# A change to a kernel

A Trainium2 kernel in raw Bass. Each change is traced through the code before it is run; then its result is given, and at the end why.

## The inputs

From the reference program:

~~~python
D_MODEL = 1024
BATCH = 1
SEQ = 512
DEPTH = 1
MEM_LEN = 256
ATT_HEADS = 16
ATT_KV_HEADS = 4
ATT_HEAD_DIM = 64
WINDOW = 128
HG_HEADS = 8
HG_DK = 128
HG_DV = D_MODEL // HG_HEADS
HG_CHUNK = 64
X_HEADS = 4
X_HEAD_DIM = D_MODEL // X_HEADS
N_GROUPS = 4
EXPERTS_PER_GROUP = 8
N_EXPERTS = N_GROUPS * EXPERTS_PER_GROUP
TOP_K = 2
EXPERT_FF = 512
EPS = 1e-6
NEG_BIG = -1e30
F_FLOOR = 1e-30
ATT_Q = ATT_HEADS * ATT_HEAD_DIM
ATT_KV = ATT_KV_HEADS * ATT_HEAD_DIM
HG_K = HG_HEADS * HG_DK
HG_V = HG_HEADS * HG_DV
IN_WIDTHS = (ATT_Q, ATT_KV, ATT_KV, HG_K, HG_K, HG_V, HG_V, D_MODEL, D_MODEL)
P_IN = ATT_Q + 2 * ATT_KV + 2 * HG_K + 2 * HG_V + 2 * D_MODEL
kernel_name = "hybrid_swa_sink_hgrn2_gated_merge_hier_moe"
_drawn_inputs = setup_inputs
def setup_inputs(seed: int = 0) -> dict:
    key = jax.random.key(seed)
    ks = jax.random.split(key, 20)
    n = jax.random.normal
    D = D_MODEL
    return {
        "x": n(ks[0], (BATCH, SEQ, D), jnp.float32),
        "mem": n(ks[1], (BATCH, MEM_LEN, D), jnp.float32),
        "mix_norm": 1.0 + 0.05 * n(ks[2], (DEPTH, D), jnp.float32),
        "w_in": n(ks[3], (DEPTH, D, P_IN), jnp.float32) * D ** -0.5,
        "b_in": 0.02 * n(ks[4], (DEPTH, P_IN), jnp.float32),
        "attn_sinks": 0.5 * n(ks[5], (DEPTH, ATT_HEADS), jnp.float32),
        "hg_lb_logits": 0.5 * n(ks[6], (DEPTH, HG_K), jnp.float32),
        "hg_out_norm": 1.0 + 0.05 * n(ks[7], (DEPTH, HG_DV), jnp.float32),
        "w_out": n(ks[8], (DEPTH, D, D), jnp.float32) * D ** -0.5,
        "cross_norm": 1.0 + 0.05 * n(ks[9], (DEPTH, D), jnp.float32),
        "mem_norm": 1.0 + 0.05 * n(ks[10], (D,), jnp.float32),
        "w_cq": n(ks[11], (DEPTH, D, D), jnp.float32) * D ** -0.5,
        "w_ckv": n(ks[12], (DEPTH, D, 2 * D), jnp.float32) * D ** -0.5,
        "w_co": n(ks[13], (DEPTH, D, D), jnp.float32) * D ** -0.5,
        "ffn_norm": 1.0 + 0.05 * n(ks[14], (DEPTH, D), jnp.float32),
        "w_router": n(ks[15], (DEPTH, D, N_GROUPS + N_EXPERTS), jnp.float32) * D ** -0.5,
        "b_router": 0.01 * n(ks[16], (DEPTH, N_GROUPS + N_EXPERTS), jnp.float32),
        "w_gate_up": n(ks[17], (DEPTH, N_EXPERTS, D, 2 * EXPERT_FF), jnp.float32) * D ** -0.5,
        "w_down": n(ks[18], (DEPTH, N_EXPERTS, EXPERT_FF, D), jnp.float32) * EXPERT_FF ** -0.5,
        "final_norm": 1.0 + 0.05 * n(ks[19], (D,), jnp.float32),
    }
def setup_inputs(seed=0):
    import zlib
    import numpy as np
    out = dict(_drawn_inputs(seed))
    spreads = {}
    factors = {'attn_sinks': 8.0,
     'cross_norm': 3.005,
     'mem_norm': 2.872,
     'ffn_norm': 2.717,
     'b_router': 6.891}
    for name, (base, spread) in spreads.items():
        noise = np.random.default_rng([zlib.crc32(name.encode()), seed]).standard_normal(out[name].shape)
        drawn = base * np.exp(spread * noise) if base else spread * noise
        out[name] = __import__('jax').numpy.asarray(drawn.astype(out[name].dtype))
    for name, factor in factors.items():
        out[name] = (out[name] * factor).astype(out[name].dtype)
    return out
~~~

## The kernel

This version passes the check below. Parts that the changes do not touch are left out, as marked.

~~~python
import numpy as np
import concourse.bass as bass
from concourse import mybir
from concourse.alu_op_type import AluOpType as ALU
from contextlib import ExitStack
F32 = mybir.dt.float32
I32 = mybir.dt.int32
U32 = mybir.dt.uint32
ACT = mybir.ActivationFunctionType
AX = mybir.AxisListType
P = 128
SEQ, D, MEM = 512, 1024, 256
NT, MT, KC = SEQ // P, MEM // P, D // P
HEADS, KVH, HD = 16, 4, 64
# ... lines 15 to 19 left out
ATT_SCALE, X_SCALE = HD ** -0.5, XD ** -0.5
# ... lines 21 to 26 left out
class Steps:
    def __init__(self, eng, sem, turn=0, per=0):
        self.eng, self.sem, self.base, self.per, self.n = eng, sem, turn * per, per, 0
    def did(self, ins):
        self.n += 1
        ins.then_inc(self.sem, 1)
    def sync(self):
        self.eng.wait_ge(self.sem, self.base + self.n)
    def link(self, ins):
        self.did(ins)
        self.sync()
    def close(self):
        assert self.n == self.per, f"{self.n} steps in a turn, not {self.per}"
class Order:
    def __init__(self, eng):
        self.eng, self.last = eng, None
    def ended(self, sem, value):
        self.last = (sem, value)
# ... lines 45 to 48 left out
def build_kernel(nc, x, mem, mix_norm, w_in, b_in, attn_sinks, hg_lb_logits, hg_out_norm, w_out, cross_norm,
                 mem_norm, w_cq, w_ckv, w_co, ffn_norm, w_router, b_router, w_gate_up, w_down, final_norm, out):
    with ExitStack() as whole:
        def sb(name, shape, dt=F32, ctx=whole):
            return ctx.enter_context(nc.sbuf_tensor(name, shape, dt))
        psum = [whole.enter_context(nc.psum_tensor(f"bank{i}", [P, 512], F32)) for i in range(8)]
        ident = sb("ident", [P, P])
# ... lines 56 to 63 left out
        bias_in, g_mix, g_mem, g_cross, g_ffn, lb_in, gn_hg = (
            cols[:, a:b] for a, b in ((0, 60), (60, 68), (68, 76), (76, 84), (84, 92), (92, 100), (100, 101)))
        x_rows = sb("x_rows", [P, NT, D])
# ... lines 67 to 78 left out
        weights_landed = {n: [whole.enter_context(nc.semaphore(f"{n}_landed{i}")) for i in range(WB)]
# ... lines 80 to 87 left out
        mem_t = sb("mem_t", [P, KC, MEM], ctx=front_scope)
# ... lines 89 to 113 left out
def setup_phase(nc, psum, v):
    g = v
    with ExitStack() as ctx:
        def sb(name, shape, dt=F32):
            return ctx.enter_context(nc.sbuf_tensor(name, shape, dt))
        def sem(name):
            return ctx.enter_context(nc.semaphore(name))
        x_t = sb("x_first", [P, KC, SEQ])
        k_mem, mem_t, h_mix, ring = g["k_mem"], g["mem_t"], g["h_mix"], g["ring"]
        x_rows = g["x_rows"]
        mem_rows = sb("mem_rows", [P, MT, D])
        squares = sb("squares", [P, D])
        diag = sb("diag", [P, NT, P])
        rstd = sb("rstd", [P, SEQ])
        ss, ln, r, a = (sb(n, [P, MT + NT]) for n in ("ss_0", "ln_0", "r_0", "a_0"))
# ... lines 129 to 133 left out
        g_mix, g_mem, lb_in = g["g_mix"], g["g_mem"], g["lb_in"]
# ... lines 135 to 137 left out
        tr_x, tr_mem, x_got, mem_got = sem("tr_x"), sem("tr_mem"), sem("x_got"), sem("mem_got")
        squared, rooted, spread, spread_mm = sem("squared"), sem("rooted"), sem("diag_set"), sem("rstd_spread")
        lb_exp, steps, h_done = sem("lb_exp"), sem("setup_steps"), sem("h_mix_set")
        mm_done, evac = sem("block_mm"), sem("block_read")
        ident, ones = g["ident"], g["ones"]
        mem_cols, x_cols = slice(0, MT), slice(MT, MT + NT)
        block = ctx.enter_context(nc.Block())
# ... lines 145 to 148 left out
                     row(92, 100, g["hg_lb_logits"][0]), row(100, 101, g["hg_out_norm"][0])]
        wide_loads = [(sinks[:], g["attn_sinks"][0].partition_broadcast(P)),
                      (v_bias[:], g["b_in"][0, C_VA:C_QH].partition_broadcast(P)),
                      (g["router_b"][:], g["b_router"][0].partition_broadcast(P)),
                      (g["i_bias"], g["b_in"][0, C_IH:C_OG].partition_broadcast(P))]
        BLOCKS = KC + 4
        @block.sync
        def _(sp):
            def weights(n):
                src = columns(g["w_ckv"], n) if n < KC else columns(g["w_in"], n - KC, C_KA)
                if n >= 4:
                    sp.wait_ge(mm_done, n - 3)
                sp.dma_start(ring[:, n % 4], src).then_inc(g["ring_landed"][n % 4], 16)
            sp.dma_start(mem_rows[:], g["mem"][0].rearrange("(n p) d -> p n d", p=P)).then_inc(mem_landed, 16)
            weights(0)
            sp.dma_start(x_rows[:], g["x"][0].rearrange("(n p) d -> p n d", p=P)).then_inc(x_landed, 16)
            for n in range(1, BLOCKS):
                weights(n)
            sp.wait_ge(x_got, KC)
            sp.dma_start(g["x_kept"], x_t[:]).then_inc(x_spilled, 16)
            for q, c in enumerate((C_FH, C_QH, C_IH, C_QA, C_OG, C_GA, C_GH)):
                sp.dma_start(g["slot_at"][q], columns(g["w_in"], 0, c)).then_inc(g["win_landed"][q], 16)
            sp.wait_ge(x_spilled, 16)
        @block.scalar
        def _(act):
# ... lines 174 to 179 left out
            def root(rows, n, cols, before):
                for t in range(n):
# ... lines 182 to 184 left out
                    act.activation(squares[:], rows[:, t], ACT.Square, scale=D ** -0.5,
                                   accum_out=ss[:, c:c + 1]).then_inc(squared, 1)
                act.wait_ge(squared, before + n)
                act.activation(ln[:, cols], ss[:, cols], ACT.Ln, bias=g["eps"][:, 0:1]).then_inc(rooted, 1)
                act.wait_ge(rooted, 1 if before == 0 else 3)
                act.activation(r[:, cols], ln[:, cols], ACT.Exp, scale=-0.5).then_inc(rooted, 1)
            act.wait_ge(mem_landed, 16)
            root(mem_rows, MT, mem_cols, 0)
            act.wait_ge(steps, 2)
# ... lines 194 to 196 left out
            for k in range(KC):
                act.wait_ge(tr_x, k + 1)
                act.activation(x_t[:, k], psum[4 + k % 2][:], ACT.Copy).then_inc(x_got, 1)
        @block.gpsimd
        def _(pool):
# ... lines 202 to 223 left out
            for l in range(LEVELS):
# ... lines 225 to 229 left out
                st.did(pool.affine_select(out=lm, in_=lm, compare_op=ALU.is_ge, fill=0.0, base=h - 1,
                                          pattern=[[2 * h, 64 // h], [0, h]], channel_multiplier=-1))
        @block.tensor
        def _(pe):
            def weights_in(n):
                pe.wait_ge(g["ring_landed"][n % 4], 16 * (n // 4 + 1))
                if n >= 4:
                    pe.wait_ge(evac, n - 3)
# ... lines 238 to 243 stand in the diff
            def spread_rstd(tiles, value):
                pe.wait_ge(spread, value)
                for t in range(tiles):
                    mm = pe.matmul(psum[6][:, t * P:(t + 1) * P], ones[:], diag[:, t], start=True, stop=True)
                mm.then_inc(spread_mm, 1)
            pe.wait_ge(const, 9)
            pe.wait_ge(mem_landed, 16)
            for k in range(KC):
                for t in range(MT):
                    c = k % 2 * MEM + t * P
                    mm = pe.transpose(psum[k // 2][:, c:c + P], mem_rows[:, t, k * P:(k + 1) * P], ident[:])
                mm.then_inc(tr_mem, 1)
# ... lines 256 to 262 stand in the diff
            for k in range(KC):
                if k >= 2:
                    pe.wait_ge(x_got, k - 1)
                for t in range(NT):
                    mm = pe.transpose(psum[4 + k % 2][:, t * P:(t + 1) * P], x_rows[:, t, k * P:(k + 1) * P], ident[:])
# ... lines 268 to 285 left out
        def _(dve):
# ... lines 287 to 290 left out
            def root(tiles, cols, first):
                dve.wait_ge(rooted, 2 if first == 0 else 4)
                newton(dve, st, r[:, cols], a[:, cols], ss[:, cols], g["eps"][:, 0:1])
                for t in range(tiles):
                    last = dve.tensor_scalar(diag[:, t], ident[:], r[:, first + t:first + t + 1], None, ALU.mult)
                last.then_inc(spread, 1)
            root(MT, mem_cols, 0)
            dve.wait_ge(spread_mm, 1)
            st.link(dve.tensor_scalar(rstd[:, 0:MEM], psum[6][:, 0:MEM], 1.0, None, ALU.mult))
            for k in range(KC):
                dve.wait_ge(tr_mem, k + 1)
                c = k % 2 * MEM
                dve.scalar_tensor_tensor(mem_t[:, k], psum[k // 2][:, c:c + MEM], g_mem[:, k:k + 1],
                                         rstd[:, 0:MEM], ALU.mult, ALU.mult).then_inc(mem_got, 1)
            dve.wait_ge(lb_exp, 1)
            st.link(dve.reciprocal(lb[:], lb_e[:]))
            st.link(dve.tensor_tensor(lb_e[:], lb_e[:], lb[:], ALU.mult))
            st.link(dve.tensor_tensor(lb[:], lb_e[:], lb_e[:], ALU.subtract))
            pk, b = g["pack"], g["bias_in"]
            for c, col in enumerate((C_FH, C_QH, C_OG, C_GA, C_GH)):
                st.did(dve.tensor_scalar(pk[:, :, c], b[:, col // P:col // P + NJ], -1.0, None, ALU.mult))
            for c, col in enumerate((C_QH, C_QA, C_OG)):
                st.did(dve.tensor_copy(pk[:, :, 5 + c], b[:, col // P:col // P + NJ]))
            st.did(dve.tensor_copy(pk[:, :, 8], lb[:]))
# ... lines 315 to 318 left out
            def keys_out(n):
                dve.wait_ge(mm_done, n + 1)
                dve.tensor_scalar(k_mem[:, n, :], psum[n % 4][:, 0:MEM], 1.0, None, ALU.mult).then_inc(evac, 1)
# ... lines 322 to 331 left out
            for q in range(2):
                n = KC + q
                dve.wait_ge(mm_done, n + 1)
                for u in range(2):
                    src = slice(u * HD, (u + 1) * HD)
                    for half in range(2):
                        last = dve.tensor_scalar(g["k_dup"][half * HD:(half + 1) * HD, 2 * q + u], psum[n % 4][src, :],
                                                 b[src, C_KA // P + q:C_KA // P + q + 1], None, ALU.add)
                last.then_inc(evac, 1)
# ... lines 341 to 346 left out
def mixer_phase(nc, psum, g):
    ident, eps = g["ident"], g["eps"]
    with ExitStack() as ctx:
        def sb(name, shape, dt=F32, c=ctx):
            return c.enter_context(nc.sbuf_tensor(name, shape, dt))
        mix = g["mix"]
        with ExitStack() as inner:
            def t2(name, shape=(P, SEQ)):
                return [sb(f"{name}{i}", list(shape), c=inner) for i in range(2)]
            def sem(name):
                return inner.enter_context(nc.semaphore(name))
            ring = g["slot_at"]
            now = t2("now", (P, 12))
            qh, kh, bb, qa, gg, ga = (t2(n) for n in ("qh", "kh", "bb", "qa", "gg", "ga"))
# ... lines 361 to 385 left out
            q_ready, v_ready, qa_ready, og_ready = sem("q_ready"), sem("v_ready"), sem("qa_ready"), sem("og_ready")
            e_used = sem("e_used")
# ... lines 388 to 395 left out
            sinke, mst, diag, ost, om, osqd, rst, fin = (sem("sink_exp"), sem("mixer_steps"), sem("diag_mm"),
# ... lines 397 to 400 left out
            def score_at(u, n):
                bank = (SA, SB_) if n < 2 else (AL0, AL1)
                c = 0 if n == 0 else P if n == 1 else (n - 2) * 2 * P
                return bank[u], c, (P if n == 0 else 2 * P)
            tiles = [(u, n, half) for u in range(2) for n in range(NT) for half in range(2) if n or half]
            tile_no = {t: i for i, t in enumerate(tiles)}
# ... lines 407 to 412 stand in the diff
                turn(0, 0, None, 0)
                with eng.Fori(0, 3) as i:
# ... lines 415 to 418 left out
            @block.sync
            def _(sp):
                win = g["w_in"][0].rearrange("(k p) f -> p k f", p=P)
                def freed(turn, q):
                    if q != 3:
                        sp.wait_ge(blocks, NB * turn + (4 if q == 2 else q + 1))
                with sp.Fori(1, NJ) as j:
                    for q in range(NB):
                        src = win[:, :, bass.ds(sp.snap(cols[q] + j * P), P)]
                        freed(j, q)
                        sp.dma_start(ring[q], src).then_inc(landed[q], 16)
                for q in range(4):
                    sp.dma_start(g["ring"][:, q], columns(g["w_out"], q)).then_inc(g["ring_landed"][q], 16)
                for n in range(KC):
                    if n < NB:
                        freed(NJ, n)
                    else:
                        sp.wait_ge(blocks, NB * (NJ + 1) + 1)
                    sp.dma_start(ring[n % NB], columns(g["w_ckv"], KC + n)).then_inc(landed[n % NB], 16)
            @block.gpsimd
            def _(pool):
# ... lines 440 to 445 left out
                def sub(l, m, mp):
                    if l < 0:
                        pool.wait_ge(proj_done, m + 1)
                        pool.wait_ge(fin, m + 1)
# ... lines 450 to 464 left out
            def _(pe):
                pe.sem_inc(blocks, NB)
                def turn(t, par, m, kv):
                    mp = 1 - par
                    for q in range(NB):
                        if t is not None:
# ... lines 471 to 475 left out
                            bank = psum[q % 2]
# ... lines 477 to 503 left out
                def level(l, m, mp):
# ... lines 505 to 508 left out
                    bank, c0 = (AL0, AL1)[l // 2 % 2], 256 * (l % 2)
# ... lines 510 to 514 left out
                def transposes(first, last):
                    for i in range(first, last):
                        u, n, half = tiles[i]
                        bank = (SA, SB_)[i // 4 % 2]
                        src = sc[:, u, n, P * half:P * half + P]
                        mm = pe.transpose(bank[:, i % 4 * P:(i % 4 + 1) * P], src, ident[:])
                    mm.then_inc(ptr, 1)
                def piece(q, m, mp):
                    if q == 0:
# ... lines 524 to 530 stand in the diff
                            k0 = max(n - 1, 0) * P
                            mm = pe.matmul(bank[:, c:c + w], qa[mp][rows, n * P:(n + 1) * P], kcur[mp][rows, k0:k0 + w],
                                           start=True, stop=True)
                        mm.then_inc(qk, 1)
                        for c in range(NT):
                            cs = slice(c * P, (c + 1) * P)
                            mm = pe.matmul(MX0[:, cs], kh[mp][:, cs], qh[mp][:, cs], start=True, stop=True)
                        mm.then_inc(diag, 1)
# ... lines 539 to 585 left out
            def _(act):
                act.preload_act_table_set(LN_EXP_SET)
                def turn(t, par, m, kv):
                    mp = 1 - par
                    for q in range(NB):
                        if t is not None:
                            bank = psum[q % 2]
# ... lines 593 to 596 left out
                            if q == 3:
                                act.activation(qa[par][:], bank[:], ACT.Identity, bias=now[par][:, 6:7]).then_inc(qa_ready, 1)
                            elif q != 2:
                                c = (0, 1, None, None, 2, 3, 4)[q]
                                if c >= 2 or not (isinstance(t, int) and t == 0):
# ... lines 602 to 607 stand in the diff
                                act.activation(f2[:], f2[:], ACT.Ln).then_inc(lns, 1)
                        else:
                            memory_rows(q)
                        if m is not None:
                            piece(q, m, mp)
                    if t is None:
                        memory_rows(NB)
                def memory_rows(n):
                    act.wait_ge(blocks, NB * (NJ + 1) + n + 1)
                    act.wait_ge(proj_done, NJ)
                    act.activation(g["v_mem"][:, :, n * P:(n + 1) * P],
                                   psum[n % 2][:, 0:MEM].rearrange("p (t f) -> p t f", f=P), ACT.Copy).then_inc(v_got, 1)
# ... lines 620 to 622 left out
                def piece(q, m, mp):
# ... lines 624 to 628 left out
                    if q == 1:
                        act.wait_ge(mxs, m + 1)
                        act.activation(den[:], den[:], ACT.Exp).then_inc(sinke, 1)
                        for i, (u, n) in enumerate(units):
                            w = slice(P if n == 0 else 0, 2 * P)
                            act.activation(sc[:, u, n, w], sc[:, u, n, w], ACT.Exp, bias=negm[:, u, n:n + 1],
                                           accum_out=rs[:, u, n:n + 1]).then_inc(pex, 1)
# ... lines 636 to 651 left out
                    if q == 6:
                        act.wait_ge(ost, m + 1)
                        act.activation(osq[:], MX0[:], ACT.Square).then_inc(osqd, 1)
                        act.wait_ge(om, m + 1)
                        act.activation(rln[:], SA[:], ACT.Ln, bias=eps[:, 0:1]).then_inc(osqd, 1)
# ... lines 657 to 666 stand in the diff
                    if t is not None:
                        st = Steps(dve, prj, t, PROJ)
                        if not (isinstance(t, int) and t == 0):
                            dve.wait_ge(proj_done, t)
                            dve.wait_ge(fin, t)
                        dve.tensor_scalar(now[par][:], g["pack"][:, t, :], 1.0, None, ALU.mult).then_inc(cur, 1)
                        dve.tensor_scalar(kcur[par][:], g["k_dup"][:, kv, :], 1.0, None, ALU.mult)
# ... lines 674 to 680 stand in the diff
                        if m is not None:
                            piece(q, m, mp, mst_)
                    if t is not None:
                        st.close()
                    if m is not None:
                        mst_.close()
                    order.last = None
                def proj(q, t, par, st):
                    bank = psum[q % 2]
                    order.wait()
# ... lines 691 to 698 left out
                    no = (0, 1, None, None, 2, 3, 4)[q]
                    ex = e[no % 2]
                    dve.wait_ge(exps, 5 * t + no + 1)
# ... lines 702 to 704 left out
                    else:
                        first.then_inc(e_used, 1)
                        dve.wait_ge(e_used, 5 * t + no + 1)
                    if q == 0:
                        st.link(dve.reciprocal(s[:], s[:]))
                        st.link(dve.tensor_scalar(s[:], s[:], now[par][:, 9:10], None, ALU.mult))
                        dve.scalar_tensor_tensor(kh[par][:], ex[:], BIG, s[:], ALU.min, ALU.mult).then_inc(e_used, 1)
                        st.did(dve.tensor_scalar(f1[:], s[:], now[par][:, 8:9], FLOOR, ALU.add, ALU.max))
                        st.sync()
                        st.link(dve.tensor_scalar(f2[:], f1[:], LN_CUT, 1.0 / LN_CUT, ALU.min, ALU.mult))
                        dve.tensor_scalar(f1[:], f1[:], LN_CUT, None, ALU.max).then_inc(gates, 1)
                        order.ended(gates, t + 1)
                    elif q == 1:
# ... lines 718 to 736 stand in the diff
                    order.wait()
                    h = 64 >> l
                    dve.wait_ge(exd, 9 * m + l + 3)
                    if l >= 4:
                        dve.wait_ge(lev, 7 * m + l - 3)
                    dk, dq = halves(dd[l % 4], h)
                    rk, rq = halves(rr[l % 4], h)
                    kk, qq = halves(kh[mp], h)[0], halves(qh[mp], h)[1]
# ... lines 745 to 747 left out
                def add(l, m, mst_, n):
                    order.wait()
                    dve.wait_ge(lev, 7 * m + l + n)
                    bank = (AL0, AL1)[l // 2 % 2]
# ... lines 752 to 762 left out
                def piece(q, m, mp, k):
                    order.wait()
                    if q == 0:
                        dve.wait_ge(proj_done, m + 1)
                        dve.wait_ge(qk, m + 1)
                        dve.wait_ge(diag, m + 1)
                        dve.tensor_tensor(aa[:], MX0[:].rearrange("p (c t) -> p c t", t=P),
                                          ident[:].unsqueeze(1).broadcast_to([P, NT, P]), ALU.mult).then_inc(ke_r, 1)
                        for i, (u, n) in enumerate(units):
                            bank, c, w = score_at(u, n)
# ... lines 773 to 781 left out
                    if q == 1:
# ... lines 783 to 785 left out
                        order.ended(k.sem, k.base + k.n)
                        mulq(0, m, mp)
                        order.wait()
                        dve.wait_ge(ke_r, 2 * m + 2)
                    if q == 2:
# ... lines 791 to 796 left out
                        for u in range(2):
                            last = dve.tensor_tensor(sc[:, u, 1:], sc[:, u, 1:],
                                                     den[:, u, 1:].unsqueeze(2).broadcast_to([P, 3, 2 * P]), ALU.mult)
                        last.then_inc(pn, 1)
# ... lines 801 to 806 left out
                    if q == 4:
# ... lines 808 to 810 left out
                        order.wait()
                        dve.wait_ge(st_mm, m + 1)
                        for c in range(3):
                            if c == 0:
                                last = dve.tensor_copy(state[:, 0], MX0[:, 0:P])
                            else:
                                last = dve.scalar_tensor_tensor(state[:, c], state[:, c - 1],
                                                                e_b[:, c * P + P - 1:c * P + P],
                                                                MX0[:, c * P:(c + 1) * P], ALU.mult, ALU.add)
                            last.then_inc(st_up, 1)
# ... lines 821 to 825 left out
                    if q == 6:
                        dve.wait_ge(pvd, m + 1)
                        order.wait()
                        k.did(dve.tensor_tensor(tmp_att[:], MX1[:], ga[mp][:], ALU.mult))
# ... lines 830 to 835 stand in the diff
def cross_phase(nc, psum, g):
    ident, eps, mix = g["ident"], g["eps"], g["mix"]
    R = g["routing"]
    NR = NG + NE
    with ExitStack() as ctx:
        def sb(name, shape, dt=F32):
            return ctx.enter_context(nc.sbuf_tensor(name, shape, dt))
        def sem(name):
            return ctx.enter_context(nc.semaphore(name))
        def over(tile, width):
            return tile[:].rearrange("p k f -> p (k f)").rearrange("p (k t) -> p k t", t=width)
        x_t = sb("x_t", [P, KC, SEQ])
        h_rows, k_mem, v_mem, ring, x_rows = g["h_rows"], g["k_mem"], g["v_mem"], g["ring"], g["x_rows"]
# ... lines 849 to 858 left out
        ss = sb("ss_c", [P, NT, KC])
# ... lines 860 to 870 left out
        sq_rows, root_s, scaled = sem("rows_squared"), sem("root_s"), sem("h_rows_scaled")
# ... lines 872 to 879 left out
        both = ln[:, 0:NT * NE].rearrange("p (t e) -> p t e", e=NE)
        rev = sb("rev", [P, EPG])
        ROUTE_EXP = (3, 21)
        LOGITS = (psum[2], psum[3], psum[6], psum[7])
        block = ctx.enter_context(nc.Block())
        @block.sync
        def _(sp):
            def weights(n):
                sp.wait_ge(mm_done, n - 3)
                src = columns((g["w_out"], g["w_cq"], g["w_co"])[n // KC], n % KC)
                sp.dma_start(ring[:, n % 4], src).then_inc(landed[n % 4], 16)
            for n in range(4, 2 * KC):
                weights(n)
            load_gate_up(sp, g, 0, 0)
            load_down(sp, g, 0, 0)
            for n in range(2 * KC, 2 * KC + 4):
                weights(n)
            load_chunk(sp, g, 1, 1, "down")
            load_chunk(sp, g, 1, 1, "gate_up_lo")
            sp.wait_ge(scores, XH)
            load_chunk(sp, g, 1, 1, "gate_up_hi")
            for n in range(2 * KC + 4, 3 * KC):
                weights(n)
            load_chunk(sp, g, 2, 2, "gate_up_lo")
            sp.wait_ge(mm_done, 3 * KC)
            load_chunk(sp, g, 2, 2, "gate_up_hi")
            load_chunk(sp, g, 2, 2, "down")
        @block.gpsimd
        def _(pool):
            pool.iota(rev[:], [[-1, EPG]], base=EPG, channel_multiplier=0,
                      allow_small_or_imprecise_dtypes=True).then_inc(consts, 1)
            pool.wait_ge(squared, 1)
            for k in range(1, KC):
                pool.wait_ge(squared, k + 1)
                if k > 1:
                    pool.wait_ge(sq_summed, k - 1)
                pool.tensor_tensor(sq[:, 0], sq[:, 0], sq[:, k], ALU.add).then_inc(sq_summed, 1)
        @block.tensor
        def _(pe):
# ... lines 919 to 1013 left out
            route_rows(0)
            for n in range(2, KC):
# ... lines 1016 to 1027 stand in the diff
            act.dma_start(x_t[:], g["x_kept"]).then_inc(x_back, 16)
            act.dma_start(w_r[:], g["w_router"][0].rearrange("(k p) f -> p k f", p=P)).then_inc(w_r_landed, 16)
            act.dma_start(gf_row[:], g["ffn_norm"][0].partition_broadcast(P)).then_inc(gf_landed, 16)
            for k in range(KC):
                act.wait_ge(evac, k + 1)
                act.activation(hg[:, k], x_t[:, k], ACT.Copy, scale=g["g_cross"][:, k:k + 1]).then_inc(hg_set, 1)
                act.activation(sq[:, k], x_t[:, k], ACT.Square).then_inc(squared, 1)
            act.wait_ge(mean_mm, 1)
            act.activation(ln[:], psum[6][:], ACT.Ln, bias=eps[:, 0:1]).then_inc(squared, 1)
            act.wait_ge(squared, KC + 1)
            act.activation(r[:], ln[:], ACT.Exp, scale=-0.5).then_inc(squared, 1)
            for h in range(XH):
# ... lines 1040 to 1042 left out
                for t in range(NT):
                    act.activation(sc[h % 2][:, t], psum[2 + t // 2][:, t % 2 * MEM:(t % 2 + 1) * MEM], ACT.Exp,
                                   bias=mx[:, h, t:t + 1], scale=X_SCALE,
                                   accum_out=rs[:, h, t:t + 1]).then_inc(exped, 1)
# ... lines 1047 to 1053 left out
            for n in range(KC):
# ... lines 1055 to 1058 left out
                for t in range(NT if n < KC - 1 else 2):
                    if n or t:
                        act.wait_ge(sq_rows, NT * n + t)
                    act.activation(squares, here[:, t], ACT.Square, scale=D ** -0.5,
                                   accum_out=ss[:, t, n:n + 1]).then_inc(sq_rows, 1)
            act.wait_ge(root_s, 1)
            act.activation(ln_s[:], mean_s[:], ACT.Ln, bias=eps[:, 0:1]).then_inc(root_s, 1)
            act.wait_ge(root_s, 2)
            act.activation(r_s[:], ln_s[:], ACT.Exp, scale=-0.5).then_inc(root_s, 1)
            act.wait_ge(rt, 1)
            act.wait_ge(back_got_v, KC)
            for t in range(NT):
                act.activation(h_rows[:, t], h_rows[:, t], ACT.Copy, scale=r_s[:, t:t + 1]).then_inc(scaled, 1)
# ... lines 1072 to 1076 left out
        def _(dve):
# ... lines 1078 to 1107 left out
            dve.sem_inc(rooted, 1)
# ... lines 1109 to 1129 left out
            def rows_scaled(n):
                dve.wait_ge(back_got, n + 1)
                c = slice(n * P, (n + 1) * P)
                dve.tensor_tensor(h_rows[:, :, c], x_rows[:, :, c],
                                  gf_row[:, c].unsqueeze(1).broadcast_to([P, NT, P]), ALU.mult).then_inc(back_got_v, 1)
            for n in range(KC):
                residual(2 * KC + n, n)
                if n >= 1:
                    rows_scaled(n - 1)
            dve.wait_ge(back_got, KC)
            for t in range(2, NT):
                here = x_rows[:, t, D - P:]
                st.link(dve.tensor_tensor_reduce(squares_v, here, here, 1.0 / D, 0.0, ALU.mult, ALU.add,
# ... lines 1143 to 1152 stand in the diff
                last = dve.scalar_tensor_tensor(lg[:, t], LOGITS[t][:, 0:NR], r_s[:, t:t + 1], g["router_b"][:],
                                                ALU.mult, ALU.add)
            k.link(last)
# ... lines 1156 to 1159 left out
            k.did(dve.tensor_tensor(gp[:], gl, bc(g1, NG), ALU.subtract))
# ... lines 1161 to 1188 left out
            k.did(dve.tensor_tensor(R["weight_1"][:], m1[:], g1[:], ALU.mult))
            k.link(dve.tensor_tensor(t1[:], t1[:], m1[:], ALU.mult))
            k.link(dve.tensor_tensor(R["weight_2"][:], t1[:], g1[:], ALU.mult))
# ... lines 1192 to 1208 left out
def expert_phase(nc, psum, g):
    ident, h_rows = g["ident"], g["h_rows"]
    R = g["routing"]
    y_dram = nc.dram_tensor("expert_out", (NE * SEQ, D), F32, kind="Internal").ap()
    FC = FF // P
    with ExitStack() as ctx:
        def sb(name, shape, dt=F32, c=ctx):
            return c.enter_context(nc.sbuf_tensor(name, shape, dt))
        def sem(name, c=ctx):
            return c.enter_context(nc.semaphore(name))
# ... lines 1219 to 1298 left out
            def _(sp):
                def turn(e, q, w, i, j):
                    if not (isinstance(e, int) and e >= NE - WB):
                        sp.wait_ge(gu_mm, e + 1)
                        load_gate_up(sp, g, e + WB, w)
                    if not (isinstance(e, int) and (e < 1 or e - 1 >= NE - WB)):
                        sp.wait_ge(dn_mm, e)
                        load_down(sp, g, e - 1 + WB, (w - 1) % WB)
                over_experts(sp, turn)
# ... lines 1308 to 1411 left out
            def _(pool):
                pool.iota(e_base[:], [[SLOTS, NE]], base=0, channel_multiplier=0,
                          allow_small_or_imprecise_dtypes=True).then_inc(e_base_set, 1)
# ... lines 1415 to 1442 left out
def overflow_pass(nc, psum, g, v):
    R = g["routing"]
# ... lines 1445 to 1452 left out
    with ExitStack() as ctx:
        picked, gathered, xr_got, turned, got, gu_mm, ex, hid, dn_mm, y_got = (v[n] for n in (
            "picked", "gathered", "xr_got", "turned", "gath_got", "gu_mm", "ex", "hid", "dn_mm", "y_got"))
        stored, landed = v["stored"][0], {n: w[0] for n, w in g["weights_landed"].items()}
# ... lines 1457 to 1459 left out
        block = ctx.enter_context(nc.Block())
# ... lines 1461 to 1468 left out
        def _(sp):
            def turn(p, e, n):
                sp.wait_ge(stored, 32 * (n + HALF))
                load_gate_up(sp, g, e, 0)
                load_down(sp, g, e, 0)
            turns(sp, turn)
        @block.tensor
        def _(pe):
            def turn(p, e, n):
                pe.wait_ge(picked, n + NE + 1)
                gather(pe, 0, R_).then_inc(gathered, 1)
                pe.wait_ge(xr_got, n + NE + 1)
                turn_rows(pe, G).then_inc(turned, 1)
                pe.wait_ge(got, n + NE + 1)
                pe.wait_ge(landed["gate_up_lo"], 16 * (n + LOADS) + 16)
                pe.wait_ge(landed["gate_up_hi"], 16 * (n + LOADS) + 16)
                gate_up(pe, 0, 0, U, range(KC)).then_inc(gu_mm, 1)
                pe.wait_ge(hid, n + NE + 1)
                turn_hidden(pe, 0, T).then_inc(hid_turned, 1)
                pe.wait_ge(hid_got, n + NE + 1)
                pe.wait_ge(landed["down"], 16 * (n + LOADS) + 16)
                down(pe, 0, 0, Y).then_inc(dn_mm, 1)
            turns(pe, turn)
        @block.scalar
        def _(act):
            act.preload_act_table_set(LN_EXP_SET)
            def turn(p, e, n):
                act.wait_ge(gathered, n + NE + 1)
                act.activation(xr[:], R_[:], ACT.Copy).then_inc(xr_got, 1)
                act.wait_ge(turned, n + NE + 1)
                act.activation(xg[:].rearrange("p c h s -> p (c h s)"), G[:], ACT.Copy).then_inc(got, 1)
                act.wait_ge(gu_mm, n + NE + 1)
                act.activation(ee[:], U[:, 0:FF // 2], ACT.Exp, scale=-1.0).then_inc(ex, 1)
                act.wait_ge(hid_turned, n + NE + 1)
                take_hidden(act, 0, T).then_inc(hid_got, 1)
                act.wait_ge(dn_mm, n + NE + 1)
                act.activation(yy[:], Y[:], ACT.Copy).then_inc(y_got, 1)
                row = bass.ds(act.snap((n + NE) * SLOTS), SLOTS)
                act.wait_ge(y_got, n + NE + 1)
                store_halves(act, row, yy, stored)
                act.wait_ge(stored, 32 * (n + HALF) + 32)
            turns(act, turn)
        @block.vector
        def _(dve):
            def turn(p, e, n):
                st = Steps(dve, used, n, 5)
                dve.wait_ge(stored, 32 * (n + HALF))
                st.link(dve.tensor_scalar(at_pass[:, 0], g["slot_row"][:, 0:NE], 0.0, None, ALU.mult))
                st.link(dve.tensor_tensor(at_pass[:], R["at_slot"][:], g["pass_first"][:, :, bass.ds(p, 1)].broadcast_to(
                    [P, NT, NE]), ALU.subtract))
                pick(dve, e, 0, at_pass).then_inc(picked, 1)
                gate, up = (U[:, c * 256:c * 256 + 256] for c in (0, 1))
                dve.wait_ge(ex, n + NE + 1)
                st.link(dve.tensor_scalar(ee[:], ee[:], BIG, 1.0, ALU.min, ALU.add))
                st.link(dve.reciprocal(ee[:], ee[:]))
                st.link(dve.tensor_tensor(hh[:], gate, ee[:], ALU.mult))
                st.close()
                dve.tensor_tensor(hh[:], hh[:], up, ALU.mult).then_inc(hid, 1)
                dve.wait_ge(hid, n + NE + 1)
            turns(dve, turn)
def finish_phase(nc, psum, g, y_dram):
    x_rows, eps, R = g["x_rows"], g["eps"], g["routing"]
    with ExitStack() as ctx:
        def sb(name, shape, dt=F32):
            return ctx.enter_context(nc.sbuf_tensor(name, shape, dt))
        def sem(name):
            return ctx.enter_context(nc.semaphore(name))
        y1, y2 = g["weights"][0][0], g["weights"][1][0]
# ... lines 1537 to 1546 stand in the diff
                for t in range(NT):
                    for y, row in ((y1, R["row_1"]), (y2, R["row_2"])):
                        pool.indirect_dma_start(out=y[:, t, :], out_offset=None, in_=table,
                                                in_offset=bass.IndirectOffsetOnAxis(ap=row[:, t:t + 1], axis=0)
                                                ).then_inc(got[t], 16)
            longest = pool.value_load(R["longest"][0:1, 0:1], min_val=0, max_val=SEQ - 1)
            with pool.If(longest >= SLOTS):
                rows_of(y_dram[:, :])
            with pool.Else():
                rows_of(y_dram[0:NE * SLOTS, :])
        @block.sync
        def _(sp):
            sp.dma_start(final_g[:], g["final_norm"].partition_broadcast(P)).then_inc(g_landed, 16)
            for t in range(NT):
# ... lines 1561 to 1600 stand in the diff
def kernel(**inputs):
    import concourse.bacc as bacc
    from concourse.bass_utils import run_bass_kernel_spmd
# ... lines 1604 to 1613 left out
~~~

## The check

Each version is built for the chip and then run in the instruction-level simulator with its race detector on. The run must end, and the outputs must be finite and agree with the reference within bounds. A version can fail by a data race, a semaphore race, a deadlock, NaN or inf, wrong values, a read of memory that it has not written, or a refusal by the build. The simulator fills memory that was never written with NaN and refuses most reads of bytes that still belong to an earlier tile. The race detector takes semaphore waits and drains, with what follows from them, as order. Queue order serves between TensorE's matmuls and transposes, except in the row-tile case below; on another engine it does not order a compute instruction's write after an earlier compute instruction's read, whatever the distance. It also counts as data races, when nothing orders them, two engines on one PSUM bank and 32-partition quadrant, reads included; two matmuls from different row tiles of one tiling mode into one bank and quadrant; and two Pool instructions in which different Q7 cores both read or both write the same 16 partitions, the cores being counted from each operand's start partition. A wait on an engine's compute instruction covers its earlier compute instructions. Most reads of SBUF or PSUM bytes last written under another tensor's name are refused, padding included.

## Change 1, to the kernel above

~~~diff
--- before.py
+++ after.py
@@ -238,6 +238,8 @@
             def memory_keys(n):
                 weights_in(n)
                 for k in range(KC):
+                    if n == 0:
+                        pe.wait_ge(mem_got, k + 1)
                     mm = pe.matmul(psum[n % 4][:, 0:MEM], ring[:, n % 4, k], mem_t[:, k], start=(k == 0),
                                    stop=(k == KC - 1))
                 mm.then_inc(mm_done, 1)
@@ -256,7 +258,6 @@
             pe.wait_ge(rows_landed, 16 * len(row_loads))
             pe.transpose(psum[7][:, 0:101], small_rows[:], ident[0:101, 0:101]).then_inc(cols_tr, 1)
             spread_rstd(MT, 1)
-            pe.wait_ge(mem_got, KC)
             memory_keys(0)
             memory_keys(1)
             pe.wait_ge(x_landed, 16)
@@ -407,6 +408,7 @@
             def halves(tile, h):
                 v = tile[:].rearrange("p (b i) -> p b i", i=2 * h)
                 return v[:, :, 0:h], v[:, :, h:2 * h]
+            PROJ, MIX, BANKS_READ = 12, 25, 24
             block = inner.enter_context(nc.Block())
             cols = (C_FH, C_QH, C_IH, C_QA, C_OG, C_GA, C_GH)
             def turns(eng, turn):
@@ -524,7 +526,7 @@
                         pe.wait_ge(proj_done, m + 1)
                         pe.wait_ge(cur2, m + 1)
                         pe.wait_ge(qa_ready, m + 1)
-                        pe.wait_ge(fin, m + 1)
+                        pe.wait_ge(mst, MIX * m + BANKS_READ)
                         for u, n in units:
                             bank, c, w = score_at(u, n)
                             rows = slice(u * HD, (u + 1) * HD)
@@ -602,6 +604,14 @@
                                     act.wait_ge(e_used, 5 * t + c - 1)
                                 act.activation(e[c % 2][:], bank[:], ACT.Exp, bias=now[par][:, c:c + 1],
                                                scale=-1.0).then_inc(exps, 1)
+                                if q == 1:
+                                    if not (isinstance(t, int) and t == 0):
+                                        act.wait_ge(fin, t)
+                                    act.activation(qh[par][:], bank[:], ACT.Identity,
+                                                   bias=now[par][:, 5:6]).then_inc(q_ready, 1)
+                                if q == 4:
+                                    act.activation(gg[par][:], bank[:], ACT.Identity,
+                                                   bias=now[par][:, 7:8]).then_inc(og_ready, 1)
                             if q == 0:
                                 act.wait_ge(gates, t + 1)
                                 act.activation(f1[:], f1[:], ACT.Ln).then_inc(lns, 1)
@@ -657,10 +667,10 @@
                         act.wait_ge(osqd, 3 * m + 2)
                         act.activation(rms[:], rln[:], ACT.Exp, scale=-0.5).then_inc(osqd, 1)
                 turns(act, turn)
-            PROJ, MIX = 11, 25
             @block.vector
             def _(dve):
                 dve.sem_inc(fin, 1)
+                dve.sem_inc(mst, MIX)
                 order = Order(dve)
                 def turn(t, par, m, kv):
                     mp = 1 - par
@@ -674,7 +684,7 @@
                         dve.tensor_scalar(vcur[par][:], g["v_kv"][:, :, bass.ds(kv * HD, HD)], 1.0, None,
                                           ALU.mult).then_inc(cur2, 1)
                         dve.wait_ge(cur, t + 1)
-                    mst_ = Steps(dve, mst, m, MIX) if m is not None else None
+                    mst_ = Steps(dve, mst, m + 1, MIX) if m is not None else None
                     for q in range(NB):
                         if t is not None:
                             proj(q, t, par, st)
@@ -718,19 +728,19 @@
                         dve.wait_ge(lns, 2 * t + 2)
                         st.did(dve.tensor_tensor(f1[:], f1[:], f2[:], ALU.add))
                         st.link(dve.reciprocal(s[:], s[:]))
-                        dve.scalar_tensor_tensor(qh[par][:], bank[:], now[par][:, 5:6], s[:], ALU.add,
-                                                 ALU.mult).then_inc(q_ready, 1)
+                        dve.wait_ge(q_ready, t + 1)
+                        st.did(dve.tensor_tensor(qh[par][:], qh[par][:], s[:], ALU.mult))
                         st.did(dve.tensor_tensor_scan(bb[par][:], g["chunk_keep"][:], f1[:], 0.0, ALU.mult, ALU.add))
                         order.ended(prj, st.base + st.n)
                     elif q == 4:
-                        dve.tensor_scalar(gg[par][:], bank[:], now[par][:, 7:8], None, ALU.add).then_inc(og_ready, 1)
-                        order.ended(og_ready, t + 1)
+                        order.ended(e_used, 5 * t + no + 1)
                     elif q == 5:
                         st.did(dve.reciprocal(ga[par][:], s[:]))
                         order.ended(prj, st.base + st.n)
                     elif q == 6:
                         st.link(dve.tensor_tensor(s[:], s[:], f1[:], ALU.mult))
                         st.link(dve.reciprocal(s[:], s[:]))
+                        dve.wait_ge(og_ready, t + 1)
                         dve.tensor_tensor(gg[par][:], gg[par][:], s[:], ALU.mult).then_inc(proj_done, 1)
                         order.ended(proj_done, t + 1)
                 def mulq(l, m, mp):
@@ -830,6 +840,7 @@
                         dve.wait_ge(osqd, 3 * m + 3)
                         newton(dve, k, rms[:], rln[:], SA[:], eps[:, 0:1])
                         k.link(dve.scalar_tensor_tensor(oo[:], MX0[:], g["gn_hg"][:, 0:1], rms[:], ALU.mult, ALU.mult))
+                        assert k.n == BANKS_READ, k.n
                         k.link(dve.tensor_tensor(oo[:], oo[:], gg[mp][:], ALU.mult))
                         dve.tensor_tensor(mix[:, m, :], oo[:], tmp_att[:], ALU.add).then_inc(fin, 1)
                 turns(dve, turn)
@@ -1016,12 +1027,17 @@
                 dense(2 * KC + n, o_x)
                 route_rows(n - 1)
             route_rows(KC - 1)
+            def keep_warm(n):
+                for _ in range(n):
+                    pe.matmul(psum[1][:], ident[:], x_t[:, 0], start=True, stop=True)
+            keep_warm(9)
             pe.wait_ge(chosen, 1)
             pe.matmul(psum[0][:, 0:NE], g["tri"][:], both[:, 0], start=True, stop=True)
             pe.matmul(psum[0][:, NE:NT * NE], g["tri"][:], both[:, 1:NT], start=True, stop=False)
             for u in range(NT - 1, 0, -1):
                 mm = pe.matmul(psum[0][:, u * NE:NT * NE], g["ones"][:], both[:, 0:NT - u], start=False, stop=(u == 1))
             mm.then_inc(counts, 1)
+            keep_warm(2)
         @block.scalar
         def _(act):
             act.preload_act_table_set(LN_EXP_SET)
@@ -1143,10 +1159,10 @@
                                                  ss[:, t, KC - 1:KC]))
             dve.wait_ge(sq_rows, NT * KC - 2)
             dve.tensor_reduce(mean_s[:], ss[:], AX.X, ALU.add).then_inc(root_s, 1)
+            rows_scaled(KC - 1)
             dve.wait_ge(root_s, 3)
             newton(dve, st, r_s[:], a_s[:], mean_s[:], eps[:, 0:1])
             k = Steps(dve, rt)
-            rows_scaled(KC - 1)
             dve.wait_ge(logits_mm, KC)
             dve.wait_ge(consts, 1)
             for t in range(NT):
@@ -1537,10 +1553,16 @@
         final_g = sb("final_g", [P, D])
         sqf = sb("sqf", [P, D])
         ss, lnf, rf, af = (sb(n, [P, NT]) for n in ("ss", "lnf", "rf", "af"))
+        ss_half = sb("ss_half", [P, NT, 2])
+        ON_PE = (2, 3)
+        diag = sb("diag_w", [P, len(ON_PE), 2, P])
         got = [sem(f"rows_back{t}") for t in range(NT)]
-        g_landed, summed, sq_done, steps, done, stored = (
-            sem(n) for n in ("g_landed", "summed", "sq_done", "fin_steps", "fin_done", "out_stored"))
+        g_landed, summed, sq_done, steps, done, stored, diag_set, pe_summed = (
+            sem(n) for n in ("g_landed", "summed", "sq_done", "fin_steps", "fin_done", "out_stored", "diag_set",
+                             "pe_summed"))
         block = ctx.enter_context(nc.Block())
+        def sum_banks(t):
+            return [psum[2 * ON_PE.index(t) + n] for n in range(2)]
         @block.gpsimd
         def _(pool):
             def rows_of(table):
@@ -1561,40 +1583,69 @@
                 sp.wait_ge(done, t + 1)
                 sp.dma_start(g["out"][0].rearrange("(n p) d -> n p d", p=P)[t], y2[:, t]).then_inc(stored, 16)
             sp.wait_ge(stored, 16 * NT)
+        @block.tensor
+        def _(pe):
+            for t in ON_PE:
+                for n, bank in enumerate(sum_banks(t)):
+                    pe.matmul(bank[:], g["ident"][:], x_rows[:, t, n * 512:(n + 1) * 512], start=True, stop=False)
+            pe.wait_ge(diag_set, 1)
+            for t in ON_PE:
+                pe.wait_ge(got[t], 32)
+                for n, bank in enumerate(sum_banks(t)):
+                    for u, y in enumerate((y1, y2)):
+                        mm = pe.matmul(bank[:], diag[:, ON_PE.index(t), u], y[:, t, n * 512:(n + 1) * 512], start=False,
+                                       stop=(u == 1))
+                    mm.then_inc(pe_summed, 1)
         @block.vector
         def _(dve):
             k = Steps(dve, steps)
+            for t in ON_PE:
+                for u, w in enumerate((R["weight_1"], R["weight_2"])):
+                    last = dve.tensor_scalar(diag[:, ON_PE.index(t), u], g["ident"][:], w[:, t:t + 1], None, ALU.mult)
+            last.then_inc(diag_set, 1)
             dve.wait_ge(g_landed, 16)
             def total(t):
                 dve.wait_ge(got[t], 32)
-                k.did(dve.tensor_scalar(y1[:, t], y1[:, t], R["weight_1"][:, t:t + 1], None, ALU.mult))
-                k.sync()
-                k.link(dve.scalar_tensor_tensor(y1[:, t], y2[:, t], R["weight_2"][:, t:t + 1], y1[:, t], ALU.mult,
+                k.link(dve.scalar_tensor_tensor(y1[:, t], y1[:, t], R["weight_1"][:, t:t + 1], x_rows[:, t], ALU.mult,
                                                 ALU.add))
-                dve.tensor_tensor(x_rows[:, t], x_rows[:, t], y1[:, t], ALU.add).then_inc(summed, 1)
+                dve.scalar_tensor_tensor(x_rows[:, t], y2[:, t], R["weight_2"][:, t:t + 1], y1[:, t], ALU.mult,
+                                         ALU.add).then_inc(summed, 1)
             def scaled(t):
-                dve.wait_ge(sq_done, 3 * t + 3)
+                dve.wait_ge(sq_done, 5 * t + 5)
                 c = slice(t, t + 1)
                 newton(dve, k, rf[:, c], af[:, c], ss[:, c], eps[:, 0:1])
-                dve.scalar_tensor_tensor(y2[:, t], x_rows[:, t], rf[:, c], final_g[:], ALU.mult,
-                                         ALU.mult).then_inc(done, 1)
+                if t in ON_PE:
+                    for n, bank in enumerate(sum_banks(t)):
+                        half = slice(n * 512, (n + 1) * 512)
+                        last = dve.scalar_tensor_tensor(y2[:, t, half], bank[:], rf[:, c], final_g[:, half], ALU.mult,
+                                                        ALU.mult)
+                else:
+                    last = dve.scalar_tensor_tensor(y2[:, t], x_rows[:, t], rf[:, c], final_g[:], ALU.mult, ALU.mult)
+                last.then_inc(done, 1)
+            total(0)
+            total(1)
             for t in range(NT):
-                total(t)
-                if t:
-                    scaled(t - 1)
-            scaled(NT - 1)
+                scaled(t)
         @block.scalar
         def _(act):
             act.preload_act_table_set(LN_EXP_SET)
             for t in range(NT):
                 c = slice(t, t + 1)
-                act.wait_ge(summed, t + 1)
-                if t:
-                    act.wait_ge(sq_done, 3 * t)
-                act.activation(sqf[:], x_rows[:, t], ACT.Square, scale=D ** -0.5, accum_out=ss[:, c]).then_inc(sq_done, 1)
-                act.wait_ge(sq_done, 3 * t + 1)
+                if t in ON_PE:
+                    halves = [bank[:] for bank in sum_banks(t)]
+                else:
+                    act.wait_ge(summed, t + 1)
+                    halves = [x_rows[:, t, n * 512:(n + 1) * 512] for n in range(2)]
+                for n, half in enumerate(halves):
+                    if t in ON_PE:
+                        act.wait_ge(pe_summed, 2 * ON_PE.index(t) + n + 1)
+                    act.activation(sqf[:, n * 512:(n + 1) * 512], half, ACT.Square, scale=D ** -0.5,
+                                   accum_out=ss_half[:, t, n:n + 1]).then_inc(sq_done, 1)
+                act.wait_ge(sq_done, 5 * t + 2)
+                act.activation(ss[:, c], ss_half[:, t, 0:1], ACT.Identity, bias=ss_half[:, t, 1:2]).then_inc(sq_done, 1)
+                act.wait_ge(sq_done, 5 * t + 3)
                 act.activation(lnf[:, c], ss[:, c], ACT.Ln, bias=eps[:, 0:1]).then_inc(sq_done, 1)
-                act.wait_ge(sq_done, 3 * t + 2)
+                act.wait_ge(sq_done, 5 * t + 4)
                 act.activation(rf[:, c], lnf[:, c], ACT.Exp, scale=-0.5).then_inc(sq_done, 1)
 _INS = ["x", "mem", "mix_norm", "w_in", "b_in", "attn_sinks", "hg_lb_logits", "hg_out_norm", "w_out", "cross_norm",
         "mem_norm", "w_cq", "w_ckv", "w_co", "ffn_norm", "w_router", "b_router", "w_gate_up", "w_down", "final_norm"]
~~~

### Trace

1. The hunks, in order.
 - Setup, PE: `memory_keys(0)` now waits `mem_got` at k + 1 inside its k loop. The single `pe.wait_ge(mem_got, KC)` before it is removed. Buffers: `mem_t`, `psum[0]`.
 - Mixer: `PROJ` goes 11 to 12, and `BANKS_READ = 24` is added. PE waits `mst` at `MIX * m + BANKS_READ` instead of `fin`. `mst` starts at 25, and turns count from m + 1.
 - Mixer: ACT writes `qh` (q == 1, `q_ready`) and `gg` (q == 4, `og_ready`). DVE multiplies `qh` in place.
 - Cross: `keep_warm` matmuls go into `psum[1]`, and `rows_scaled(KC - 1)` moves ahead of newton.
 - Finish: token tiles 2 and 3 are summed on PE into `psum[0..3]` through `diag_w`. Squares are taken in halves, so `sq_done` rises by 5 per tile.

2. Setup, banks of the transposes. PE writes `psum[k // 2][:, c:c + P]` with `c = k % 2 * MEM + t * P`.
 - k = 0 fills `psum[0]` columns 0–255 and k = 1 fills columns 256–511.
 - k = 2 and 3 go to `psum[1]`, and k = 6 and 7 to `psum[3]`.
 - All 128 partitions are covered.
 - DVE drains them in order: `dve.wait_ge(tr_mem, k + 1)`, then the `scalar_tensor_tensor` from `psum[k // 2][:, c:c + MEM]` into `mem_t[:, k]`, which increments `mem_got`.

3. Setup, the moved wait. `memory_keys(0)` writes `psum[n % 4][:, 0:MEM]`, which is `psum[0]` columns 0–255.
 - Trip k = 0: the wait is `mem_got` >= 1, so DVE's read of `psum[0]` columns 0–255 and its write of `mem_t[:, 0]` are complete. The matmul then writes `psum[0]`.
 - Question: is DVE's k = 1 operation, which reads `psum[0]` columns 256–511, finished by then? It makes `mem_got` 2, and the k = 0 matmul does not ask for 2.

4. Other orders that might cover that pair.
 - `weights_in(0)` waits `ring_landed[0]` at 16, a DMA; its `evac` wait applies only from n = 4.
 - `rows_landed` is also a DMA.
 - `spread_rstd(MT, 1)` waits `spread` at 1, which DVE increments before it reads any mem block.
 - In the other direction, DVE's k = 1 read waits only on `tr_mem` >= 2, incremented before these matmuls.
 - No wait orders the two accesses either way. The removed `mem_got` >= 8 was the line that did.

5. Does this matter, since the columns are disjoint? The Trainium skill's PSUM page says collisions go by bank and 32-partition quadrant, not by address, with a PE write against a DVE read among the colliding pairs. The race check counts the same. Here the bank is 0 and all four quadrants are shared.
 - DVE goes from k = 0 to k = 1 at once because `tr_mem` is already high, while `mem_got` = 1 releases PE. The two would therefore run side by side whenever the weights have landed.
 - Trip k = 1 asks for `mem_got` 2 and is covered. A middle trip, k = 4, asks for 5; DVE is then on banks 2 and 3 while PE writes bank 0, with no clash. The last, k = 7, asks for 8.
 - `memory_keys(1)` writes `psum[1]` after `mem_got` 8, so it is ordered.
 - The data hazard on `mem_t` is closed by the k + 1 waits; only the bank pair at k = 0 is left open.

6. Mixer counts.
 - q == 1 swaps a `q_ready` increment for `st.did`, so `PROJ` rises by one to 12.
 - For m = 0, PE waits `mst` >= 24 against the initial 25. For m = 1 it waits 49; turn 0 has base 25, so 49 is its 24th step. For m = 7 it waits 199, and turn 6 has base 175 plus 24.
 - `assert k.n == BANKS_READ` sits after the last printed read of `MX0`. The `MX1` read in `tmp_att` is an earlier step of the same turn.
 - Other uses of `mst` in the left-out lines cannot be seen.

7. Mixer, the buffers moved to ACT.
 - The ACT write of `qh[par]` waits `fin` at t, which is 1 (the initial increment) plus t − 1 ended turns. That covers turn t − 2, the last user of that parity.
 - The `gg` write at q == 4 is later on the same engine, after that wait.
 - DVE waits `q_ready` >= t + 1 before its in-place product and `og_ready` >= t + 1 before the `gg` product.
 - `qh` readers wait `proj_done` >= m + 1, incremented by a later DVE instruction, which covers the product. ACT may read a PSUM operand here.

8. Cross.
 - `rows_scaled(KC - 1)` keeps its own wait, `back_got` >= 8. newton's inputs still come after `root_s` >= 3.
 - newton's result is read directly after it in `scaled` of the passing finish phase, so losing the gap after it leaves `r_s` as it was there.
 - `keep_warm` writes all 512 columns of `psum[1]` from `x_t[:, 0]`. Which engines still read bank 1 at that point lies in left-out lines (`dense`, `route_rows`), and nothing is concluded.

9. Finish, PE sums.
 - Each bank opens with one `start=True` identity matmul, followed by two accumulating ones: x + w1·y1 + w2·y2. There is one group per bank.
 - `diag_set` comes after all four diag writes, and `got[t]` >= 32 needs both gathers.
 - For t = 2, ACT waits `pe_summed` 1 then 2 for banks 0 and 1; for t = 3, 3 then 4 for banks 2 and 3.
 - DVE reads banks 0 and 1 only at `sq_done` >= 15, after both ACT squares, while ACT moves to banks 2 and 3. No pair meets.

10. Finish, SBUF and counts.
 - `sq_done` gets 2 + 1 + 1 + 1 = 5 per tile: for t = 0 the waits are 2, 3, 4 and DVE's 5; for t = 3, 17, 18, 19 and 20.
 - `sqf` is rewritten in the next tile only after the 5t + 2 wait.
 - `y2[:, t]` is overwritten after its readers: for t = 0 and 1 through `summed`, for t = 2 and 3 through `pe_summed`, both behind `sq_done`.
 - DVE does totals 0 and 1 first and needs nothing later, so no cycle appears.

11. Weighing. Mixer, cross and finish show no printed fault. In the setup phase, the first matmul of `memory_keys(0)` into `psum[0]` and DVE's k = 1 read of the same bank stand with no order on any schedule. It is met first, before any output exists, and its disjoint columns do not excuse it. The forecast is a data race by PSUM bank conflict.

Verdict before the run: it fails with a data race (chance of passing: 4 in 100).

### Result

The version failed with a data race.

~~~text
PsumBankConflict: PSUM bank conflict (core 0): PE WRITE(bank0) and the earlier DVE READ(bank0) both use PSUM bank 0, partitions 0-31, and nothing orders them: the earlier instruction is DVE instruction #11 and engine PE is only synchronized with DVE instructions through #10.
Prior Instruction I-458 : DVE TensorScalarPtr wait:S[tr_mem]>=2 out=[dt.float32@mem_t_set+256:[[2048, 128], [1, 256]]] in=[dt.float32@bank0_set+256:[[512, 128], [1, 256]], dt.float32@cols_set+69:[[101, 128], [1, 1]], dt.float32@rstd_set:[[512, 128], [1, 256]]] op0=AluOpType.mult reverse0=False op1=AluOpType.mult reverse1=False apply_transpose=False is_tensor_scalar_addr=False is_scalar_tensor_tensor=True is_tensor_tensor_scan=False negate_second_output=False  update:S[mem_got]++1
Current Instruction I-212 :  PE Matmult wait:S[mem_got]>=1 out=[dt.float32@bank0_set:[[512, 128], [1, 256]]] in=[dt.float32@mem_t_set:[[2048, 128], [1, 256]], dt.float32@ring_set:[[4096, 128], [1, 128]]] start_tensor_calc=True stop_tensor_calc=False tile_size=(128, 128) tile_position=(0, 0) 
~~~

## Trying a fix

Steps 3 to 5 found it: DVE instruction #11, waiting `tr_mem`>=2, is the k = 1 read of bank0+256, and the PE write waits only `mem_got`>=1, covering #10. The first matmul must wait for 2; later trips already do.

~~~diff
--- before.py
+++ after.py
@@ -240,5 +240,5 @@
                 for k in range(KC):
                     if n == 0:
-                        pe.wait_ge(mem_got, k + 1)
+                        pe.wait_ge(mem_got, max(k + 1, 2))
                     mm = pe.matmul(psum[n % 4][:, 0:MEM], ring[:, n % 4, k], mem_t[:, k], start=(k == 0),
                                    stop=(k == KC - 1))
~~~

`mem_got` reaches 2 only after DVE has read both halves of bank 0, so every write of `memory_keys(0)` follows both reads. The trips from k = 1 on keep their counts. Both `tr_mem` increments come before this wait in PE order, so no cycle arises. The remaining risk is a fault hidden behind this one: bank 1 under `keep_warm`, or a use of `mst` in left-out mixer lines. The printed counts of the mixer and finish phases agree. Chance of passing: 87 in 100.

The patched version passed the check.

The run confirms that waiting for 2 removes the conflict, and no second fault showed; it was not run on a chip. The patch cures the fault: every matmul of `memory_keys(0)` now follows both reads of bank 0. It gives up the overlap of the first matmul with DVE's k = 1 step and keeps the rest of the early start. Transposing blocks 0 and 1 into a bank that `memory_keys(0)` does not write is another place to mend.

## Why change 1 failed

The deciding rule is in the check's text: two engines on one bank and quadrant, with nothing to order them, conflict whatever the columns. The Trainium skill's PSUM page states the same hazard. Before the change, `pe.wait_ge(mem_got, KC)` put all eight DVE reads ahead of the first matmul.

A chip would be harmed if the two accesses overlap: the page reports `PSUM_COLLISION` and wrong data in the colliding read.

The trace in hindsight. The forecast was right. Step 3 decided it, by asking whether `mem_got` >= 1 covers DVE's k = 1 read; steps 4 and 5 closed off any other order and the excuse of disjoint columns.

Recounted: the waits 24, 49 and 199 on `mst`, five `sq_done` increments per tile, and the 15 that guards banks 0 and 1 in the finish phase all hold.

Step 8 left bank 1 under `keep_warm` open because the lines are left out, and leaned on the finish phase for newton's last result. Step 6 left other uses of `mst` open. The patched version keeps all these lines, so the simulator's check settles those doubts for its own run, not for the chip.

To carry over. When one full wait is split into a wait per loop trip, check for each trip which PSUM bank it uses, and whether another engine has an access to the same bank and quadrant that the trip's wait does not cover and nothing else orders, even at other columns.
